# A change to a kernel

A Trainium2 kernel in raw Bass. Each change is traced through the code before it is run; then its result is given, and at the end why.

## The inputs

From the reference program:

~~~python
D_MODEL = 1024
BATCH = 1
SEQ = 2048
DEPTH = 1
D_MIX = D_MODEL
GLA_HEADS = 4
GLA_DV = 128
GLA_DK = 64
GLA_KEY = GLA_HEADS * GLA_DK
GLA_VAL = GLA_HEADS * GLA_DV
GATE_RANK = 16
GATE_TAU = 16.0
CHUNK = 64
CONV_CH = D_MIX - GLA_VAL
CONV_GROUPS = 8
CONV_W = 31
D_FF = 4 * D_MODEL
EPS = 1e-6
OFF_Q = 0
OFF_K = OFF_Q + GLA_KEY
OFF_V = OFF_K + GLA_KEY
OFF_G = OFF_V + GLA_VAL
OFF_A = OFF_G + GLA_VAL
OFF_C = OFF_A + GATE_RANK
D_IN = OFF_C + 2 * CONV_CH
kernel_name = "hybrid_gla_conformer_conv_block"
_drawn_inputs = setup_inputs
def setup_inputs(seed: int = 0) -> dict:
    key = jax.random.key(seed)
    ks = jax.random.split(key, 16)
    f32 = jnp.float32
    nrm = lambda k, shape, s: jax.random.normal(k, shape, f32) * s
    return {
        "x": jax.random.normal(ks[0], (BATCH, SEQ, D_MODEL), f32),
        "norm1_g": 1.0 + nrm(ks[1], (DEPTH, D_MODEL), 0.02),
        "w_in": nrm(ks[2], (DEPTH, D_MODEL, D_IN), D_MODEL ** -0.5),
        "w_gate_up": nrm(ks[3], (DEPTH, GATE_RANK, GLA_KEY), GATE_RANK ** -0.5),
        "b_gate": nrm(ks[4], (DEPTH, GLA_KEY), 0.1),
        "gla_norm_g": 1.0 + nrm(ks[5], (DEPTH, GLA_DV), 0.02),
        "conv_w": nrm(ks[6], (DEPTH, CONV_W, CONV_CH), CONV_W ** -0.5),
        "conv_b": nrm(ks[7], (DEPTH, CONV_CH), 0.02),
        "conv_norm_g": 1.0 + nrm(ks[8], (DEPTH, CONV_CH), 0.02),
        "conv_norm_b": nrm(ks[9], (DEPTH, CONV_CH), 0.02),
        "w_out": nrm(ks[10], (DEPTH, D_MIX, D_MODEL), D_MIX ** -0.5),
        "norm2_g": 1.0 + nrm(ks[11], (DEPTH, D_MODEL), 0.02),
        "w_mlp_in": nrm(ks[12], (DEPTH, D_MODEL, D_FF), D_MODEL ** -0.5),
        "w_mlp_out": nrm(ks[13], (DEPTH, D_FF, D_MODEL), D_FF ** -0.5),
        "final_norm_g": 1.0 + nrm(ks[14], (D_MODEL,), 0.02),
    }
def setup_inputs(seed=0):
    import zlib
    import numpy as np
    out = dict(_drawn_inputs(seed))
    spreads = {}
    factors = {'norm1_g': 2.837,
     'b_gate': 3.227,
     'gla_norm_g': 6.154,
     'conv_b': 12.181,
     'conv_norm_g': 46.253,
     'conv_norm_b': 46.171,
     'norm2_g': 9.822,
     'final_norm_g': 8.237}
    for name, (base, spread) in spreads.items():
        noise = np.random.default_rng([zlib.crc32(name.encode()), seed]).standard_normal(out[name].shape)
        drawn = base * np.exp(spread * noise) if base else spread * noise
        out[name] = __import__('jax').numpy.asarray(drawn.astype(out[name].dtype))
    for name, factor in factors.items():
        out[name] = (out[name] * factor).astype(out[name].dtype)
    return out
~~~

## The kernel

This version passes the check below. Parts that the changes do not touch are left out, as marked.

~~~python
from contextlib import ExitStack
import concourse.bass as bass
from concourse import mybir
F32 = mybir.dt.float32
F32R = mybir.dt.float32r
BF16 = mybir.dt.bfloat16
I32 = mybir.dt.int32
ALU = mybir.AluOpType
ACT = mybir.ActivationFunctionType
P = 128
D_MODEL = 1024
SEQ = 2048
HEADS = 4
DV = 128
DK = 64
KEY = HEADS * DK
VAL = HEADS * DV
RANK = 16
TAU = 16.0
CONV_CH = D_MODEL - VAL
CONV_GROUP = CONV_CH // 8
TAPS = 31
HALO = TAPS - 1
D_FF = 4 * D_MODEL
EPS = 1e-6
OFF_Q = 0
OFF_K = OFF_Q + KEY
OFF_V = OFF_K + KEY
OFF_G = OFF_V + VAL
OFF_A = OFF_G + VAL
OFF_C = OFF_A + RANK
KT = D_MODEL // P
BLK = 512
NB = SEQ // BLK
TT = BLK // P
CT = CONV_CH // P
PAIRS = HEADS // 2
LEVELS = [64, 32, 16, 8, 4, 2, 1]
NL = len(LEVELS)
NE = NL + 2
UNIT = 512
STAGES = 4
SLOTS = 4
CONV_UNITS = 2 * 2 * CT
FRONT_UNITS = CONV_UNITS + 2 * (KEY // P) * 2 + KT + 2 * HEADS
OUT_UNITS = 2 * KT
BLOCK_UNITS = FRONT_UNITS + OUT_UNITS
OUT_END = BLOCK_UNITS - CONV_UNITS
HALF = 1024
NH = SEQ // HALF
HT = HALF // P
FC = 256
FT = FC // P
NF = D_FF // FC
def three_products(nc, out, w_hi, w_lo, x_hi, x_lo, first, last):
    nc.tensor.matmul(out, w_hi, x_hi, start=first, stop=False)
    nc.tensor.matmul(out, w_hi, x_lo, start=False, stop=False)
    return nc.tensor.matmul(out, w_lo, x_hi, start=False, stop=last)
def block_steps(mix, nxt):
    before = (lambda *x: [x]) if mix else (lambda *x: [])
    unit = 0
    def take(name, arg, n):
        nonlocal unit
        unit += n
        return (name, arg, unit - n, n)
    s = [("x_load", 0), ("x_load", 1)] if nxt else []
    s += [("z",), take("qk", 0, 2), ("gate", 0)] + before("gn_mixed", 0) + [take("qk", 1, 2), ("gate", 1)]
    s += before("gn_mixed", 1) + [take("qk", 2, 2), ("decay",)] + before("gn_mixed", 2) + before("gn_mixed", 3)
    s += [("gla_expo", 0), take("qk", 3, 2)]
    fill = [take("v", 0, 1), ("gla_decayed", 0)] + [take("v", k, 1) for k in range(1, KT)] + [("v_done", unit - 1)]
    v_end = unit
    gates = [take("g", h, 2) for h in range(HEADS)]
    if nxt:
        gates[2:2] = [("x_norm", 0), ("x_norm", 1)]
        gates += [("x_tr", 0), ("x_load", 2), ("x_tr", 1), ("x_load", 3)]
    fill += gates
    prep = [("x_norm", 2), ("x_norm", 3)] if nxt else []
    if mix:
        half0 = [take("out", (0, k), 1) for k in range(KT)]
        fill += half0[:1] + prep[:1] + half0[1:2] + prep[1:] + half0[2:3] + [("res_load", 0)] + half0[3:]
        fill += [("out_done", 0, unit - 1)]
        prep = []
    fill += prep
    if nxt:
        fill += [("x_tr", 2), ("x_tr", 3)]
    if mix:
        half1 = [take("out", (1, k), 1) for k in range(KT)]
        fill += half1[:2] + [("store", 0)] + half1[2:4] + [("res_load", 1)] + half1[4:] + [("out_done", 1, unit - 1)]
    taps_end = unit
    if nxt:
        for j in range(CT):
            fill += [take("conv_gate", j, 2)]
            if j == 1:
                fill += before("store", 1)
            fill += [take("conv_in", j, 2)]
    elif mix:
        fill += [("store", 1)]
    end = unit
    start, span = (V_GLA, GLA_SPAN) if mix and nxt else (V_GLA, GLA_SPAN_SHORT)
    events = []
    for c in range(TT):
        o, r = start + span * c, span / 9
        events += [(o, ("gla_scores", c, 0)), (o, ("gla_select", c, 0))]
        if c + 1 < TT:
            events += [(o + 1 * r, ("gla_expo", c + 1))]
        events += [(o + 2 * r, ("gla_scores", c, 1)), (o + 2 * r, ("gla_select", c, 1))]
        if c + 1 < TT:
            events += [(o + 3.5 * r, ("gla_decayed", c + 1))]
        events += [(max(o + 4.5 * r, v_end + 0.5), ("gla_out", c))]
    last = events[-1][0]
    events += [(last + u, (n,)) for u, n in zip(GN_UNITS, ("gn_square", "gn_sum", "gn_rstd"))]
    cn = [("cn_mean", 0), ("cn_mean", 1), ("cn_var", 0), ("cn_var", 1)] + [("cn_mixed", j) for j in range(CT)]
    cn_units = CN_UNITS if nxt else [0] * len(cn)
    events += [(taps_end + u, e) for u, e in zip(cn_units, cn)]
    events.sort(key=lambda e: e[0])
    at = fill[0][2]
    filled = []
    for f in fill:
        while events and len(f) == 4 and events[0][0] <= at:
            filled.append(events.pop(0)[1])
        filled.append(f)
        if len(f) == 4:
            at += f[3]
    s += filled + [e for _, e in events]
    todo, steps, left = EARLY_TAPS, [], taps_end
    early_from = end - 2 * EARLY_STEPS
    for f in s:
        steps.append(f)
        if len(f) == 4:
            last = f[2] + f[3]
            if last <= taps_end:
                n = EARLY_TAPS + (ALL_TAPS - EARLY_TAPS) * last // left - todo
# ... lines 133 to 140 left out
def first_steps():
    s = []
    for j in range(CT):
        s += [("conv_gate", j, 4 * j, 2), ("conv_in", j, 4 * j + 2, 2)]
        if j >= CT - EARLY_STEPS // 2:
            k = j - (CT - EARLY_STEPS // 2)
            s += [("early_taps", k * 2 * EARLY_TAPS // EARLY_STEPS, 2 * EARLY_TAPS // EARLY_STEPS)]
    return s
def last_steps():
    s = [("gn_mixed", h) for h in range(HEADS)]
    s += [("res_load", 0)] + [("out", (0, k), k, 1) for k in range(KT)] + [("out_done", 0, KT - 1)]
    half1 = [("out", (1, k), KT + k, 1) for k in range(KT)]
    s += half1[:3] + [("store", 0), ("res_load", 1)] + half1[3:] + [("out_done", 1, 2 * KT - 1), ("store", 1)]
    return s
EARLY_STEPS = 2
EARLY_TAPS = 16
ALL_TAPS = TAPS * CT
V_GLA = 13
GLA_SPAN = 8
GLA_SPAN_SHORT = 5.5
GN_UNITS = [1, 3, 5]
CN_UNITS = [2, 4, 5, 6, 8, 9, 12, 14]
def mixer_block(nc, x, norm1_g, w_in, w_gate_up, b_gate, gla_norm_g, conv_w, conv_b,
                conv_norm_g, conv_norm_b, w_out, h_dram):
    with ExitStack() as ctx:
        def sb(name, shape, dt=F32):
            return ctx.enter_context(nc.sbuf_tensor(name, shape, dt))
        def sem(name):
            return ctx.enter_context(nc.semaphore(name))
        x_nat = sb("x_nat", [P, 2, D_MODEL])
        g1_row = sb("g1_row", [P, D_MODEL])
        ssq = sb("ssq", [P, TT])
        rstd = sb("rstd", [P, TT])
        neg_half = sb("neg_half", [P, 1])
# ... lines 175 to 198 left out
        o_sb = sb("o_sb", [P, HEADS, BLK])
# ... lines 200 to 204 left out
        gn_r = fac[:, 0:NE - 1, :, :].rearrange("p e a c -> p (e a c)").rearrange("p (h t) -> p h t", h=HEADS)
# ... lines 206 to 209 left out
        decay = sb("decay", [P, 2, PAIRS])
        qk = sb("qk", [P, PAIRS, P])
# ... lines 212 to 222 left out
        gn_col = sb("gn_col", [P, 1])
        acc = ctx.enter_context(nc.psum_tensor("acc", [P, 8, 512], F32))
# ... lines 225 to 234 left out
        x_norm = sem("x_norm")
# ... lines 236 to 253 left out
        cn_mean_pe, cn_dev, cn_sq, cn_var_pe, cn_rs, cn_n, cn_sig, cn_aff, cn_f, cn_hi, cn_lo = (
            sem(n) for n in ("cn_mean_pe", "cn_dev", "cn_sq", "cn_var_pe", "cn_rs", "cn_n",
                             "cn_sig", "cn_aff", "cn_f", "cn_hi", "cn_lo"))
        gn_sq, gn_sum_pe, gn_rs, gn_n, gn_f, gn_hi, gn_lo = (
            sem(n) for n in ("gn_sq", "gn_sum_pe", "gn_rs", "gn_n", "gn_f", "gn_hi", "gn_lo"))
# ... lines 259 to 273 left out
        FIRST = first_steps()
        START = block_steps(False, True)
        BODY = block_steps(True, True)
        END = block_steps(True, False)
        LAST = last_steps()
        def base(b):
            if isinstance(b, int) and b <= 0:
                return 0 if b < 0 else CONV_UNITS
            return b * BLOCK_UNITS if not (isinstance(b, int) and b == NB) else NB * BLOCK_UNITS - OUT_UNITS
        def run(eng, do):
            for s in FIRST:
                do(s, -1)
            for s in START:
                do(s, 0)
            with eng.Fori(1, NB - 1) as b:
                for s in BODY:
                    do(s, b)
            for s in END:
                do(s, NB - 1)
            for s in LAST:
                do(s, NB)
        LAST_UNIT = NB * BLOCK_UNITS
        assert all(n % STAGES == 0 for n in (CONV_UNITS, FRONT_UNITS, OUT_UNITS))
        LOWS = 2 * TT
        def first(b):
            return isinstance(b, int) and b <= 0
        def pair(step):
            return range(step[1] * 2, step[1] * 2 + 2)
        w_in_t = w_in.rearrange("(k p) e -> p k e", p=P)
# ... lines 303 to 318 left out
        STREAMS = [sources(steps) for steps in (FIRST, START, BODY, END, LAST)]
        assert [len(u) for u in STREAMS] == [CONV_UNITS, FRONT_UNITS, BLOCK_UNITS, OUT_END, OUT_UNITS]
        @block.sync
        def _(sp):
            def load(n, src, before):
                if before is not None:
                    sp.wait_ge(w_lo_ok, before)
                dst = w_raw[:, n % STAGES, :]
                if len(src.shape) == 3:
                    dst = dst.rearrange("p (k e) -> p k e", e=P)
                sp.dma_start(dst, src).then_inc(w_ld[n % STAGES], 16)
            def load_ahead(b, i):
                n = i + SLOTS + STAGES
                kind = 2 if not isinstance(b, int) else b + 1 if b < 1 else b
                if n < len(STREAMS[kind]):
                    src = STREAMS[kind][n]
                elif kind < 4:
                    src = STREAMS[kind + 1][n - len(STREAMS[kind])]
                else:
                    return
                load(n, src, base(b) + n - STAGES + 1)
            def x_load(b, t):
                if not (isinstance(b, int) and b == 0 and t < 2):
                    sp.wait_ge(xt_pe, b * 2 * TT + 2 * (t - 1))
                if isinstance(b, int):
                    src = x_t[:, b * TT + t, :]
                else:
                    src = x_t[:, bass.ds(b * TT + t, 1), :].rearrange("p a d -> p (a d)")
                sp.dma_start(x_nat[:, t % 2, :], src).then_inc(x_ld[t % 2], 16)
            def tok(ap, b, half):
                if isinstance(b, int):
                    return ap[:, b * TT:b * TT + TT, half * 512:half * 512 + 512]
                return ap[:, bass.ds(b * TT, TT), half * 512:half * 512 + 512]
            def res_load(m, half):
                sp.wait_ge(h_st, (m * 2 + half + 1) * 16)
                if half == 0:
                    sp.wait_ge(x_ssq, NB * TT if isinstance(m, int) else (m + 3) * TT)
                sp.dma_start(res[:, :, :], tok(x_t, m, half)).then_inc(res_ld, 16)
            def h_store(m, half):
                sp.wait_ge(sum_ok, m * LOWS + (half + 1) * TT)
                sp.dma_start(tok(h_t, m, half), res[:, :, :]).then_inc(h_st, 16)
# ... lines 360 to 365 left out
            for dst, src in ((bg_col, b_gate), (cb_col, conv_b), (cg_col, conv_norm_g), (cnb_col, conv_norm_b)):
                sp.dma_start(dst[:, :], src).then_inc(consts_ld, 16)
            sp.dma_start(gn_col[:, :], gla_norm_g).then_inc(h_st, 16)
            sp.dma_start(cw_col[:, :, :], conv_w).then_inc(consts_ld, 16)
            def do(step, b):
                name = step[0]
                if name in ("conv_gate", "conv_in", "qk", "g", "v", "out"):
                    for i in range(step[3]):
                        load_ahead(b, step[2] + i)
                elif name == "x_load":
                    x_load(b + 1, step[1])
                elif name == "res_load":
                    res_load(b - 1, step[1])
                elif name == "store":
                    h_store(b - 1, step[1])
# ... lines 381 to 389 left out
        def _(pool):
            n_made = [0]
            def mk(ins):
                n_made[0] += 1
                ins.then_inc(made, 1)
# ... lines 395 to 405 left out
            mk(nc.gpsimd.memset(u_sb[:, :, BLK:BLK + HALO], 0.0))
            pool.wait_ge(made, n_made[0])
            for g in range(P // CONV_GROUP):
                r = slice(g * CONV_GROUP, (g + 1) * CONV_GROUP)
                mk(nc.gpsimd.memset(mean_grp[r, r], 1.0 / CONV_GROUP))
                pool.wait_ge(made, n_made[0])
            mk(nc.gpsimd.affine_select(out=ident[:, :], in_=ident[:, :], compare_op=ALU.not_equal, fill=1.0,
                                       base=0, pattern=[[-1, P]], channel_multiplier=1))
            for lv, s in enumerate(LEVELS):
                m = lvl_mask[:, lv, :].rearrange("p (n s) -> p n s", s=s)
                n = P // (2 * s)
                mk(nc.gpsimd.affine_select(out=m, in_=m, compare_op=ALU.is_ge, fill=0.0, base=0,
                                           pattern=[[-2 * s, n], [0, s]], channel_multiplier=1))
            pool.wait_ge(made, n_made[0])
            for lv, s in enumerate(LEVELS):
                m = lvl_mask[:, lv, :].rearrange("p (n s) -> p n s", s=s)
# ... lines 422 to 425 left out
            def split_lo(g, slot, stage):
                pool.wait_ge(w_hi_ok, g + 1)
                nc.gpsimd.tensor_tensor(w_lo[:, slot, :], w_raw[:, stage, :], w_hi[:, slot, :].bitcast(F32),
                                        ALU.subtract).then_inc(w_lo_ok, 1)
            def split_next(b, i):
                n = i + SLOTS
                if isinstance(b, int) and base(b) + n >= LAST_UNIT:
                    return
                split_lo(base(b) + n, n % SLOTS, n % STAGES)
            def x_rs(b, t):
                pool.wait_ge(x_ssq, b * TT + t + 1)
                for i, (a, const, op) in enumerate(((ssq, inv_d, ALU.mult), (rstd, eps_col, ALU.add),
                                                    (rstd, neg_half, ALU.pow))):
                    if i > 0:
                        pool.wait_ge(x_rstd, (b * TT + t) * 3 + i)
                    nc.gpsimd.tensor_tensor(rstd[:, t:t + 1], a[:, t:t + 1], const[:, :], op).then_inc(x_rstd, 1)
            def do(step, b):
                name = step[0]
                if name in ("conv_gate", "conv_in", "qk", "g", "v", "out"):
                    for i in range(step[3]):
                        split_next(b, step[2] + i)
                elif name == "x_norm":
                    x_rs(b + 1, step[1])
                elif name == "gla_decayed":
                    c = step[1]
                    t = slice(c * P, (c + 1) * P)
                    pool.wait_ge(fac_ok, b * TT + c + 1)
                    if c == 0:
                        pool.wait_ge(qk_ok, b * 4 + 4)
                    if c > 0 or not first(b):
                        pool.wait_ge(score_pe, (b * TT + c) * PAIRS)
                        pool.wait_ge(kT_pe, b * TT + c)
                    if c > 1:
                        pool.wait_ge(o_pe, b * TT + c - 1)
                    elif not first(b):
                        pool.wait_ge(o_pe, b * TT + c - 1)
                    nc.gpsimd.tensor_tensor(k_end[:, :, :], k_sb[:, :, t], fac[:, NL, :, :], ALU.mult)
                    nc.gpsimd.tensor_tensor(q_in[:, c % 2, :, :], q_sb[:, :, t], fac[:, NL + 1, :, :], ALU.mult)
                    nc.gpsimd.tensor_tensor(qk[:, :, :], q_sb[:, :, t], k_sb[:, :, t], ALU.mult)
                    for lv, s in enumerate(LEVELS):
                        f4 = fac[:, lv, :, :].rearrange("p a (n h s) -> p a n h s", h=2, s=s)
                        k4 = k_sb[:, :, t].rearrange("p a (n h s) -> p a n h s", h=2, s=s)
                        q4 = q_sb[:, :, t].rearrange("p a (n h s) -> p a n h s", h=2, s=s)
                        o4 = ke[:, lv, :, :].rearrange("p a (n h s) -> p a n h s", h=2, s=s)
                        nc.gpsimd.tensor_tensor(o4[:, :, :, 0, :], k4[:, :, :, 0, :], f4[:, :, :, 0, :], ALU.mult)
                        ins = nc.gpsimd.tensor_tensor(qe[:, lv, :, :].rearrange("p a (n s) -> p a n s", s=s),
                                                      q4[:, :, :, 1, :], f4[:, :, :, 1, :], ALU.mult)
                    ins.then_inc(ke_ok, 1)
                elif name == "cn_var":
                    for j in pair(step):
                        pool.wait_ge(cn_rs, b * CT * 2 + 4 * step[1] + 3 + j % 2)
                        nc.gpsimd.tensor_tensor(y_sb[:, j, :], y_sb[:, j, :], nr[:, j, :], ALU.mult).then_inc(cn_n, 1)
                elif name == "cn_mixed":
                    j = step[1]
                    pool.wait_ge(cn_sig, b * CT + j + 1)
                    pool.wait_ge(cn_aff, b * CT + j + 1)
                    nc.gpsimd.tensor_tensor(y_sb[:, j, :], y_sb[:, j, :], nr[:, j, :], ALU.mult).then_inc(cn_f, 1)
                    pool.wait_ge(cn_hi, b * CT + j + 1)
                    nc.gpsimd.tensor_tensor(mix_lo[:, HEADS + j, :], y_sb[:, j, :],
                                            mix_hi[:, HEADS + j, :].bitcast(F32), ALU.subtract).then_inc(cn_lo, 1)
                elif name == "gn_mixed":
                    m, h = b - 1, step[1]
                    pool.wait_ge(gn_n, m * HEADS + h + 1)
                    nc.gpsimd.tensor_tensor(o_sb[:, h, :], o_sb[:, h, :], silu_g[:, h, :], ALU.mult).then_inc(gn_f, 1)
                    pool.wait_ge(gn_hi, m * HEADS + h + 1)
                    nc.gpsimd.tensor_tensor(mix_lo[:, h, :], o_sb[:, h, :],
                                            mix_hi[:, h, :].bitcast(F32), ALU.subtract).then_inc(gn_lo, 1)
            for t in range(TT):
# ... lines 494 to 498 left out
        def _(act):
            act.wait_ge(made, MADE)
            def split_hi(g, slot, stage, b, n):
                act.wait_ge(w_ld[stage], (stage_round(b, n) + 1) * 16)
                if not (isinstance(g, int) and g < SLOTS):
                    act.wait_ge(w_used, g - SLOTS + 1)
                nc.scalar.activation(w_hi[:, slot, :], w_raw[:, stage, :], ACT.Copy).then_inc(w_hi_ok, 1)
            def stage_round(b, n):
                if isinstance(b, int):
                    return (base(b) + n) // STAGES
                return b * (BLOCK_UNITS // STAGES) + n // STAGES
            def split_next(b, i):
                n = i + SLOTS
                if isinstance(b, int) and base(b) + n >= LAST_UNIT:
                    return
                split_hi(base(b) + n, n % SLOTS, n % STAGES, b, n)
            def x_sq(b, t):
                act.wait_ge(x_ld[t % 2], (b * 2 + t // 2 + 1) * 16)
                if not (first(b) and t == 0):
                    act.wait_ge(x_ssq, b * TT + t)
                if not first(b):
                    act.wait_ge(x_norm, (b - 1) * TT + t + 1)
                    if not (isinstance(b, int) and b == 1):
                        act.wait_ge(h_st, ((b - 2) * 2 + 1) * 16)
                nc.scalar.activation(junk, x_nat[:, t % 2, :], ACT.Square,
                                     accum_out=ssq[:, t:t + 1]).then_inc(x_ssq, 1)
            def xt_hi(b, t):
                for g in range(2):
                    act.wait_ge(xt_pe, b * 2 * TT + 2 * t + g + 1)
                    src = acc[:, X_BANKS[t][g], :].rearrange("p (k c) -> p k c", c=P)
                    nc.scalar.activation(xT_hi[:, g * 4:g * 4 + 4, t * P:(t + 1) * P], src,
                                         ACT.Copy).then_inc(xt_hi_ok, 1)
            def do(step, b):
# ... lines 532 to 560 left out
                elif name == "qk":
# ... lines 562 to 566 left out
                    nc.scalar.activation(dst, acc[:, QK_BANK[j], :], ACT.Copy,
                                         scale=DK ** -0.5 if j < PAIRS else 1.0).then_inc(qk_ok, 1)
                elif name == "v_done":
                    if not first(b):
                        act.wait_ge(upd_pe, b * TT)
                    for t in range(TT):
                        if t < TT - 1:
                            act.wait_ge(v_pe, b * (TT - 1) + t + 1)
                        else:
                            act.wait_ge(w_used, base(b) + step[1] + 1)
                        nc.scalar.activation(v_sb[:, t, :], acc[:, V_BANK[t], :], ACT.Copy).then_inc(v_ok, 1)
                elif name == "g":
                    j = step[1]
                    act.wait_ge(w_used, base(b) + step[2] + 2)
                    if j >= 2:
                        act.wait_ge(silu_ok, b * HEADS + j - 1)
                    else:
                        act.wait_ge(cum_ok, (b + 1) * PAIRS * TT)
                    nc.scalar.activation(sig[:, j % 2, :], acc[:, G_BANK[j], :], ACT.Sigmoid).then_inc(gsig_ok, 1)
                elif name == "x_norm":
                    x_sq(b + 1, step[1])
                elif name == "x_tr":
                    xt_hi(b + 1, step[1])
                elif name == "gla_expo":
                    c = step[1]
                    act.wait_ge(expo_ok, b * TT + c + 1)
                    if c > 1 or not first(b):
                        act.wait_ge(state_ok, (b * TT + c - 1) * HEADS)
                    nc.scalar.activation(decay[:, c % 2, :], cum[:, :, (c + 1) * P - 1], ACT.Exp, scale=1.0 / TAU)
                    nc.scalar.activation(fac[:, 0:NL + 1, :, :], fac[:, 0:NL + 1, :, :], ACT.Exp, scale=1.0 / TAU)
                    nc.scalar.activation(fac[:, NL + 1, :, :], cum[:, :, c * P:(c + 1) * P], ACT.Exp,
                                         scale=1.0 / TAU).then_inc(fac_ok, 1)
                elif name == "gla_scores" and step[2] == 0:
                    c = step[1]
                    act.wait_ge(kT_pe, b * TT + c + 1)
                    if c > 0 or not first(b):
# ... lines 603 to 605 left out
                elif name == "gla_out":
                    c = step[1]
                    act.wait_ge(o_pe, b * TT + c + 1)
                    if c == 0 and not first(b):
                        act.wait_ge(gn_lo, b * HEADS)
                    nc.scalar.activation(o_sb[:, :, c * P:(c + 1) * P], acc[:, 6, :].rearrange("p (h c) -> p h c", c=P),
                                         ACT.Copy).then_inc(o_ok, 1)
                elif name == "cn_mean":
                    for j in pair(step):
                        act.wait_ge(cn_dev, b * CT + j + 1)
                        nc.scalar.activation(nr[:, j, :], y_sb[:, j, :], ACT.Square).then_inc(cn_sq, 1)
                elif name == "cn_var":
                    for j in pair(step):
                        act.wait_ge(cn_var_pe, b * CT + j + 1)
                        nc.scalar.activation(nr[:, j, :], acc[:, CN_BANK[j], :], ACT.Ln,
                                             bias=eps_col[:, :]).then_inc(cn_rs, 1)
                    for j in pair(step):
                        act.wait_ge(cn_rs, b * CT * 2 + 4 * step[1] + 1 + j % 2)
                        nc.scalar.activation(nr[:, j, :], nr[:, j, :], ACT.Exp, scale=-0.5).then_inc(cn_rs, 1)
                elif name == "cn_mixed":
                    j = step[1]
                    act.wait_ge(cn_n, b * CT + j + 1)
                    nc.scalar.activation(nr[:, j, :], y_sb[:, j, :], ACT.Sigmoid, bias=cnb_col[:, j:j + 1],
                                         scale=cg_col[:, j:j + 1]).then_inc(cn_sig, 1)
                    act.wait_ge(cn_f, b * CT + j + 1)
                    if not first(b):
                        act.wait_ge(w_used, base(b) + OUT_END)
                    nc.scalar.activation(mix_hi[:, HEADS + j, :], y_sb[:, j, :], ACT.Copy).then_inc(cn_hi, 1)
                elif name == "gn_square":
                    act.wait_ge(ke_ok, (b + 1) * TT)
                    act.wait_ge(o_ok, (b + 1) * TT)
                    for h in range(HEADS):
                        nc.scalar.activation(gn_r[:, h, :], o_sb[:, h, :], ACT.Square).then_inc(gn_sq, 1)
                elif name == "gn_rstd":
                    for h in range(HEADS):
                        act.wait_ge(gn_sum_pe, b * HEADS + h + 1)
                        nc.scalar.activation(gn_r[:, h, :], acc[:, GN_BANK[h], :], ACT.Ln,
                                             bias=eps_col[:, :]).then_inc(gn_rs, 1)
                    for h in range(HEADS):
                        act.wait_ge(gn_rs, b * HEADS * 2 + h + 1)
                        nc.scalar.activation(gn_r[:, h, :], gn_r[:, h, :], ACT.Exp, scale=-0.5).then_inc(gn_rs, 1)
                elif name == "gn_mixed":
                    m, h = b - 1, step[1]
                    act.wait_ge(gn_f, m * HEADS + h + 1)
                    nc.scalar.activation(mix_hi[:, h, :], o_sb[:, h, :], ACT.Copy).then_inc(gn_hi, 1)
            for t in range(TT):
                x_sq(0, t)
                xt_hi(0, t)
            act.wait_ge(consts_ld, CONSTS)
            nc.scalar.activation(wz[:, :, 0, :], wz_raw[:, :, :], ACT.Copy).then_inc(wz_ok, 1)
            for g in range(SLOTS):
                split_hi(g, g, g, -1, g)
            run(act, do)
        @block.vector
        def _(dve):
            dve.wait_ge(made, MADE)
            dve.wait_ge(consts_ld, CONSTS)
            dve.wait_ge(h_st, 16)
            def carry_wait():
                nc.vector.tensor_copy(pace[:, :], one_col[:, :])
            def tap(m, i):
                a, k = divmod(i, 2 * TAPS)
                k, j = k // 2, 2 * a + k % 2
                if k == 0:
# ... lines 670 to 672 left out
                    nc.vector.tensor_scalar(y_sb[:, j, :], u_sb[:, j, 0:BLK], cw_col[:, j, 0:1],
                                            cb_col[:, j:j + 1], ALU.mult, ALU.add).then_inc(tap_ok, 1)
                else:
                    dve.wait_ge(tap_ok, m * ALL_TAPS + i - 1)
                    nc.vector.scalar_tensor_tensor(out=y_sb[:, j, :], in0=u_sb[:, j, k:k + BLK],
                                                   scalar=cw_col[:, j, k:k + 1], in1=y_sb[:, j, :],
                                                   op0=ALU.mult, op1=ALU.add).then_inc(tap_ok, 1)
            def x_nrm(b, t):
                dve.wait_ge(x_rstd, (b * TT + t + 1) * 3)
                nc.vector.scalar_tensor_tensor(out=x_nat[:, t % 2, :], in0=x_nat[:, t % 2, :],
                                               scalar=rstd[:, t:t + 1], in1=g1_row[:, :],
                                               op0=ALU.mult, op1=ALU.mult).then_inc(x_norm, 1)
            def xt_low(b, t):
                for g in range(2):
                    dve.wait_ge(xt_hi_ok, b * 2 * TT + 2 * t + g + 1)
                    src = acc[:, X_BANKS[t][g], :].rearrange("p (k c) -> p k c", c=P)
                    at = (slice(None), slice(g * 4, g * 4 + 4), slice(t * P, (t + 1) * P))
                    nc.vector.tensor_tensor(xT_lo[at], src, xT_hi[at].bitcast(F32), ALU.subtract).then_inc(low_ok, 1)
            def do(step, b):
                name = step[0]
                if name == "conv_in":
                    m, j = b + 1, step[1]
                    if not first(m):
                        dve.wait_ge(tap_ok, m * ALL_TAPS - (0 if j >= 2 else 2 * TAPS))
                    nc.vector.tensor_copy(u_sb[:, j, 0:HALO], u_sb[:, j, BLK:BLK + HALO]).then_inc(u_ok, 1)
                    dve.wait_ge(w_used, base(b) + step[2] + 2)
                    dve.wait_ge(csig_ok, m * CT + j + 1)
                    dve.wait_ge(u_ok, m * 2 * CT + 2 * j + 1)
                    nc.vector.tensor_tensor(u_sb[:, j, HALO:HALO + BLK], acc[:, 1, :], sig[:, j % 2, :],
                                            ALU.mult).then_inc(u_ok, 1)
                elif name == "taps" or name == "early_taps":
                    for i in range(step[1], step[1] + step[2]):
# ... lines 705 to 720 left out
                elif name == "g":
# ... lines 722 to 725 left out
                    nc.vector.tensor_tensor(silu_g[:, j, :], acc[:, G_BANK[j], :], sig[:, j % 2, :],
                                            ALU.mult).then_inc(silu_ok, 1)
                elif name == "x_norm":
                    x_nrm(b + 1, step[1])
# ... lines 730 to 741 left out
                elif name == "gla_expo":
                    c = step[1]
                    if c == 0:
                        dve.wait_ge(cum_ok, (b + 1) * 2 * TT)
                        if not first(b):
                            dve.wait_ge(gn_n, b * HEADS)
                    if c > 0 or not first(b):
                        dve.wait_ge(ke_ok, b * TT + c)
# ... lines 750 to 779 left out
                elif name == "gla_out":
# ... lines 781 to 784 left out
                    for h in range(HEADS):
                        a, r = h // 2, slice(h % 2 * DK, h % 2 * DK + DK)
                        nc.vector.scalar_tensor_tensor(out=state[r, h, :], in0=state[r, h, :],
                                                       scalar=decay[r, c % 2, a:a + 1],
                                                       in1=acc[r, 7, KEY + a * DV:KEY + (a + 1) * DV],
                                                       op0=ALU.mult, op1=ALU.add).then_inc(state_ok, 1)
                elif name == "cn_mean":
                    for j in pair(step):
                        dve.wait_ge(cn_mean_pe, b * CT + j + 1)
                        nc.vector.tensor_tensor(y_sb[:, j, :], y_sb[:, j, :], acc[:, CN_BANK[j], :],
                                                ALU.subtract).then_inc(cn_dev, 1)
                elif name == "cn_mixed":
                    j = step[1]
                    dve.wait_ge(cn_sig, b * CT + j + 1)
                    nc.vector.tensor_scalar(y_sb[:, j, :], y_sb[:, j, :], cg_col[:, j:j + 1], cnb_col[:, j:j + 1],
                                            ALU.mult, ALU.add).then_inc(cn_aff, 1)
                elif name == "gn_mixed":
                    m, h = b - 1, step[1]
                    dve.wait_ge(gn_rs, m * HEADS * 2 + HEADS + h + 1)
                    nc.vector.scalar_tensor_tensor(out=o_sb[:, h, :], in0=o_sb[:, h, :], scalar=gn_col[:, 0:1],
                                                   in1=gn_r[:, h, :], op0=ALU.mult, op1=ALU.mult).then_inc(gn_n, 1)
            for t in range(TT):
                x_nrm(0, t)
                xt_low(0, t)
            dve.wait_ge(wz_ok, 1)
            nc.vector.tensor_tensor(wz[:, :, 1, :], wz_raw[:, :, :], wz[:, :, 0, :].bitcast(F32),
                                    ALU.subtract).then_inc(wz_ok, 1)
            run(dve, do)
        @block.tensor
        def _(pe):
            pe.wait_ge(made, MADE)
            pe.wait_ge(consts_ld, CONSTS)
            def x_tr(b, t):
                pe.wait_ge(x_norm, b * TT + t + 1)
                free_banks_x(b, t)
                for g in range(2):
                    bank = X_BANKS[t][g]
                    for k in range(4):
                        kk = g * 4 + k
                        ins = nc.tensor.transpose(acc[:, bank, k * P:(k + 1) * P],
                                                  x_nat[:, t % 2, kk * P:(kk + 1) * P], ident[:, :])
                    ins.then_inc(xt_pe, 1)
            def free_banks_x(m, t):
                if t < 2:
                    if not first(m):
                        pe.wait_ge(*((v_ok, m * TT) if t == 0 else (silu_ok, m * HEADS)))
                elif isinstance(m, int) and m < 2:
                    pe.wait_ge(low_ok, m * LOWS + (4 if t == 2 else 2))
                else:
                    pe.wait_ge(sum_ok, (m - 1) * LOWS - TT)
            def weights(b, i):
                pe.wait_ge(w_lo_ok, base(b) + i + 1)
            def column_tile(step, b, bank):
                for i in range(2):
                    n = step[2] + i
                    weights(b, n)
                    for k in range(4):
                        kk = i * 4 + k
                        c = slice(k * P, (k + 1) * P)
                        ins = three_products(nc, acc[:, bank, :], w_hi[:, n % SLOTS, c], w_lo[:, n % SLOTS, c],
                                             xT_hi[:, kk, :], xT_lo[:, kk, :], kk == 0, kk == KT - 1)
                    ins.then_inc(w_used, 1)
            def do(step, b):
# ... lines 848 to 890 left out
                elif name == "v":
                    k = step[1]
                    if k == 0:
                        pe.wait_ge(qk_ok, b * 4 + 4)
                        if not first(b):
                            pe.wait_ge(cn_rs, b * CT * 2)
                    weights(b, step[2])
                    slot = step[2] % SLOTS
# ... lines 899 to 955 left out
                elif name == "cn_var":
                    if step[1] > 0:
                        pe.wait_ge(cn_rs, b * CT * 2 + 2)
                    else:
                        pe.wait_ge(cn_dev, (b + 1) * CT)
# ... lines 961 to 964 left out
                elif name == "gla_scores":
# ... lines 966 to 968 left out
                    if c == 0 and a == 0:
                        if not first(b):
                            pe.wait_ge(gn_rs, b * HEADS * 2)
                    else:
                        pe.wait_ge(probs_ok, ((b * TT + c) * PAIRS + a) * (NL + 1))
# ... lines 974 to 1018 left out
CONSTS = 16 * (1 + 1 + 2 + 4 + 1)
MADE = 12 + P // CONV_GROUP + 1 + 2 * NL
QK_BANK = [1, 1, 1, 0]
G_BANK = [1, 0, 1, 0]
X_BANKS = [(4, 5), (0, 1), (0, 1), (4, 5)]
OUT_BANK = [(4, 5, 0, 1), (0, 1, 4, 5)]
V_BANK = [1, 0, 4, 5]
GN_BANK = [2, 3, 6, 7]
CN_BANK = [4, 5, 4, 5]
def mlp_block(nc, h_dram, norm2_g, w_mlp_in, w_mlp_out, final_norm_g, out):
    with ExitStack() as ctx:
        def sb(name, shape, dt=F32):
            return ctx.enter_context(nc.sbuf_tensor(name, shape, dt))
        def sem(name):
            return ctx.enter_context(nc.semaphore(name))
# ... lines 1034 to 1052 left out
        ps = ctx.enter_context(nc.psum_tensor("ps", [P, 8, 512], F32))
# ... lines 1054 to 1074 left out
        NG = HT * 2
        NT = HT * 2
        def up_n(half, f):
            return f * 4 + (half + 1) * NT
        def add_n(half, f):
            return f * NG + (half + 1) * NT
# ... lines 1081 to 1096 left out
                def step_weights(f):
                    for i in range(2 * FT):
                        if half > 0 or not isinstance(f, int):
                            sp.wait_ge(m_lo_ok, (f + half * NF - 1) * 2 * FT + i + 1)
                        if i < FT:
                            src = w1_t[:, :, bass.ds(f * FC + i * P, P)]
                            dst = raw[:, i, :].rearrange("p (k c) -> p k c", c=P)
                        else:
                            src = w2_t[:, bass.ds(f * FT + i - FT, 1), :].rearrange("p a d -> p (a d)")
                            dst = raw[:, i, :]
                        sp.dma_start(dst, src).then_inc(m_ld[i], 16)
# ... lines 1108 to 1114 left out
        @block.gpsimd
        def _(pool):
            nc.gpsimd.memset(m_neg_half[:, :], -0.5)
            nc.gpsimd.memset(m_eps[:, :], EPS)
            nc.gpsimd.memset(m_inv_d[:, :], 1.0 / D_MODEL)
            nc.gpsimd.memset(m_ident[:, :], 0.0).then_inc(m_made, 1)
            pool.wait_ge(m_made, 1)
            nc.gpsimd.affine_select(out=m_ident[:, :], in_=m_ident[:, :], compare_op=ALU.not_equal, fill=1.0,
                                    base=0, pattern=[[-1, P]], channel_multiplier=1).then_inc(m_made, 1)
            def row_rstd(ready, done, n, t):
                pool.wait_ge(ready, n + 1)
                for i, (a, const, op) in enumerate(((m_ssq, m_inv_d, ALU.mult), (m_rstd, m_eps, ALU.add),
                                                    (m_rstd, m_neg_half, ALU.pow))):
                    if i > 0:
                        pool.wait_ge(done, 3 * n + i)
                    nc.gpsimd.tensor_tensor(m_rstd[:, t:t + 1], a[:, t:t + 1], const[:, :], op).then_inc(done, 1)
            for half in range(NH):
                for t in range(HT):
                    if half > 0:
                        pool.wait_ge(fin_ok, (half - 1) * HT + t + 1)
                    row_rstd(sq_ok, rs_ok, half * HT + t, t)
                with pool.Fori(half * NF, (half + 1) * NF) as f:
                    for i in range(2 * FT):
                        pool.wait_ge(m_hi_ok, f * 2 * FT + i + 1)
                        nc.gpsimd.tensor_tensor(m_lo[:, i, :], raw[:, i, :], m_hi[:, i, :].bitcast(F32),
                                                ALU.subtract).then_inc(m_lo_ok, 1)
                for t in range(HT):
                    pool.wait_ge(hn_ok, half * HT + t + 1)
                    row_rstd(fsq_ok, frs_ok, half * HT + t, t)
        @block.scalar
        def _(act):
            def split_hi(f, i):
                act.wait_ge(m_ld[i], (f + 1) * 16)
                nc.scalar.activation(m_hi[:, i, :], raw[:, i, :], ACT.Copy).then_inc(m_hi_ok, 1)
            def ff(half, f, i):
                act.wait_ge(up_pe, up_n(half, f) + i + 1)
                if i == 0:
                    act.wait_ge(add_ok, add_n(half, f))
                nc.scalar.activation(relu[:, i, :], ps[:, i, :], ACT.Relu).then_inc(relu_ok, 1)
            def ff_high(f, i):
                t, q = i // 2, i % 2
                act.wait_ge(sqr_ok, f * 4 + i + 1)
                nc.scalar.activation(ff_hi[:, t, q * 512:(q + 1) * 512], relu[:, i, :], ACT.Copy).then_inc(ff_hi_ok, 1)
# ... lines 1158 to 1193 left out
        def _(dve):
            dve.wait_ge(rows_ld, 32)
            for half in range(NH):
                for t in range(HT):
# ... lines 1198 to 1201 left out
                    nc.vector.scalar_tensor_tensor(out=hn[:, t % 2, :], in0=h_sb[:, t, :], scalar=m_rstd[:, t:t + 1],
                                                   in1=g2_row[:, :], op0=ALU.mult, op1=ALU.mult).then_inc(hn_ok, 1)
                    for g in range(2):
                        dve.wait_ge(relu_ok, half * NF * 4 + 2 * n + g + 1)
# ... lines 1206 to 1208 left out
                with dve.Fori(half * NF, (half + 1) * NF) as f:
                    for i in range(4):
                        t, q = i // 2, i % 2
                        dve.wait_ge(relu_ok, up_n(half, f) + i + 1)
                        nc.vector.tensor_tensor(relu[:, i, :], relu[:, i, :], relu[:, i, :], ALU.mult).then_inc(sqr_ok, 1)
                        dve.wait_ge(ff_hi_ok, f * 4 + i + 1)
                        c = slice(q * 512, (q + 1) * 512)
# ... lines 1216 to 1222 left out
                for t in range(HT):
                    n = half * HT + t
                    dve.wait_ge(frs_ok, 3 * (n + 1))
                    nc.vector.scalar_tensor_tensor(out=h_sb[:, t, :], in0=h_sb[:, t, :], scalar=m_rstd[:, t:t + 1],
                                                   in1=gf_row[:, :], op0=ALU.mult, op1=ALU.mult).then_inc(fin_ok, 1)
        @block.tensor
        def _(pe):
# ... lines 1230 to 1274 left out
def hybrid_block(nc, x, norm1_g, w_in, w_gate_up, b_gate, gla_norm_g, conv_w, conv_b, conv_norm_g,
                 conv_norm_b, w_out, norm2_g, w_mlp_in, w_mlp_out, final_norm_g, out):
    h_dram = nc.dram_tensor("h_dram", [SEQ, D_MODEL], F32).ap()
    mixer_block(nc, x, norm1_g, w_in, w_gate_up, b_gate, gla_norm_g, conv_w, conv_b, conv_norm_g,
                conv_norm_b, w_out, h_dram)
    mlp_block(nc, h_dram, norm2_g, w_mlp_in, w_mlp_out, final_norm_g, out)
_INS = ["x", "norm1_g", "w_in", "w_gate_up", "b_gate", "gla_norm_g", "conv_w", "conv_b", "conv_norm_g",
        "conv_norm_b", "w_out", "norm2_g", "w_mlp_in", "w_mlp_out", "final_norm_g"]
_PER_CHANNEL = ["b_gate", "gla_norm_g", "conv_w", "conv_b", "conv_norm_g", "conv_norm_b"]
def kernel(**inputs):
# ... lines 1285 to 1289 left out
    for name in _INS:
# ... lines 1291 to 1297 left out
        args.append(nc.dram_tensor(f"in_{name}", a.shape, mybir.dt.from_np(a.dtype), kind="ExternalInput").ap())
    out = nc.dram_tensor("out_h", [SEQ, D_MODEL], F32, kind="ExternalOutput").ap()
# ... lines 1300 to 1303 left out
~~~

## The check

Each version is built for the chip and then run in the instruction-level simulator with its race detector on. The run must end, and the outputs must be finite and agree with the reference within bounds. A version can fail by a data race, a semaphore race, a deadlock, NaN or inf, wrong values, a read of memory that it has not written, or a refusal by the build. The simulator fills memory that was never written with NaN and refuses most reads of bytes that still belong to an earlier tile. The race detector takes semaphore waits and drains, with what follows from them, as order. Queue order serves between TensorE's matmuls and transposes, except in the row-tile case below; on another engine it does not order a compute instruction's write after an earlier compute instruction's read, whatever the distance. It also counts as data races, when nothing orders them, two engines on one PSUM bank and 32-partition quadrant, reads included; two matmuls from different row tiles of one tiling mode into one bank and quadrant; and two Pool instructions in which different Q7 cores both read or both write the same 16 partitions, the cores being counted from each operand's start partition. A wait on an engine's compute instruction covers its earlier compute instructions. Most reads of SBUF or PSUM bytes last written under another tensor's name are refused, padding included.

## Change 1, to the kernel above

~~~diff
--- before.py
+++ after.py
@@ -64,20 +64,22 @@
         unit += n
         return (name, arg, unit - n, n)
     s = [("x_load", 0), ("x_load", 1)] if nxt else []
-    s += [("z",), take("qk", 0, 2), ("gate", 0)] + before("gn_mixed", 0) + [take("qk", 1, 2), ("gate", 1)]
-    s += before("gn_mixed", 1) + [take("qk", 2, 2), ("decay",)] + before("gn_mixed", 2) + before("gn_mixed", 3)
-    s += [("gla_expo", 0), take("qk", 3, 2)]
-    fill = [take("v", 0, 1), ("gla_decayed", 0)] + [take("v", k, 1) for k in range(1, KT)] + [("v_done", unit - 1)]
+    s += [("z",), take("qk", 0, 2), ("gate", 0), take("qk", 1, 2), ("gate", 1)] + before("gn_mixed", 0)
+    s += [("decay",), take("qk", 2, 2)] + before("gn_mixed", 1) + [take("qk", 3, 2), ("gla_expo", 0), ("gla_factors", 0)]
+    s += before("gn_mixed", 2)
+    fill = [take("v", 0, 1), ("gla_decayed", 0)] + before("gn_mixed", 3) + [take("v", k, 1) for k in range(1, KT)] + [("v_done", unit - 1)]
     v_end = unit
     gates = [take("g", h, 2) for h in range(HEADS)]
     if nxt:
-        gates[2:2] = [("x_norm", 0), ("x_norm", 1)]
+        gates[1:1] = [("x_sq", 0)]
+        gates[3:3] = [("x_norm", 0), ("x_sq", 1)]
+        gates[6:6] = [("x_norm", 1)]
         gates += [("x_tr", 0), ("x_load", 2), ("x_tr", 1), ("x_load", 3)]
     fill += gates
-    prep = [("x_norm", 2), ("x_norm", 3)] if nxt else []
+    prep = [("x_sq", 2), ("x_norm", 2), ("x_sq", 3), ("x_norm", 3)] if nxt else []
     if mix:
         half0 = [take("out", (0, k), 1) for k in range(KT)]
-        fill += half0[:1] + prep[:1] + half0[1:2] + prep[1:] + half0[2:3] + [("res_load", 0)] + half0[3:]
+        fill += half0[:1] + prep[:1] + half0[1:2] + prep[1:3] + half0[2:3] + [("res_load", 0)] + prep[3:] + half0[3:]
         fill += [("out_done", 0, unit - 1)]
         prep = []
     fill += prep
@@ -100,17 +102,20 @@
     events = []
     for c in range(TT):
         o, r = start + span * c, span / 9
+        if c + 1 < TT:
+            events += [(o, ("gla_expo", c + 1))]
         events += [(o, ("gla_scores", c, 0)), (o, ("gla_select", c, 0))]
         if c + 1 < TT:
-            events += [(o + 1 * r, ("gla_expo", c + 1))]
+            events += [(o + 1 * r, ("gla_factors", c + 1))]
         events += [(o + 2 * r, ("gla_scores", c, 1)), (o + 2 * r, ("gla_select", c, 1))]
         if c + 1 < TT:
             events += [(o + 3.5 * r, ("gla_decayed", c + 1))]
         events += [(max(o + 4.5 * r, v_end + 0.5), ("gla_out", c))]
     last = events[-1][0]
     events += [(last + u, (n,)) for u, n in zip(GN_UNITS, ("gn_square", "gn_sum", "gn_rstd"))]
-    cn = [("cn_mean", 0), ("cn_mean", 1), ("cn_var", 0), ("cn_var", 1)] + [("cn_mixed", j) for j in range(CT)]
-    cn_units = CN_UNITS if nxt else [0] * len(cn)
+    cn = [("cn_mean", 0), ("cn_mean", 1), ("cn_var", 0), ("cn_var", 1)]
+    cn += [("cn_rstd",)] + [("cn_mixed", j) for j in range(CT)]
+    cn_units = CN_UNITS if nxt else [0.2] * len(cn)
     events += [(taps_end + u, e) for u, e in zip(cn_units, cn)]
     events.sort(key=lambda e: e[0])
     at = fill[0][2]
@@ -158,8 +163,8 @@
 V_GLA = 13
 GLA_SPAN = 8
 GLA_SPAN_SHORT = 5.5
-GN_UNITS = [1, 3, 5]
-CN_UNITS = [2, 4, 5, 6, 8, 9, 12, 14]
+GN_UNITS = [0.5, 2, 3.6]
+CN_UNITS = [2, 4, 5, 6, 7, 8, 9, 11, 13]
 def mixer_block(nc, x, norm1_g, w_in, w_gate_up, b_gate, gla_norm_g, conv_w, conv_b,
                 conv_norm_g, conv_norm_b, w_out, h_dram):
     with ExitStack() as ctx:
@@ -444,7 +449,7 @@
                 if name in ("conv_gate", "conv_in", "qk", "g", "v", "out"):
                     for i in range(step[3]):
                         split_next(b, step[2] + i)
-                elif name == "x_norm":
+                elif name == "x_sq":
                     x_rs(b + 1, step[1])
                 elif name == "gla_decayed":
                     c = step[1]
@@ -471,9 +476,9 @@
                         ins = nc.gpsimd.tensor_tensor(qe[:, lv, :, :].rearrange("p a (n s) -> p a n s", s=s),
                                                       q4[:, :, :, 1, :], f4[:, :, :, 1, :], ALU.mult)
                     ins.then_inc(ke_ok, 1)
-                elif name == "cn_var":
-                    for j in pair(step):
-                        pool.wait_ge(cn_rs, b * CT * 2 + 4 * step[1] + 3 + j % 2)
+                elif name == "cn_rstd":
+                    for j in range(CT):
+                        pool.wait_ge(cn_rs, b * CT * 2 + CT + j + 1)
                         nc.gpsimd.tensor_tensor(y_sb[:, j, :], y_sb[:, j, :], nr[:, j, :], ALU.mult).then_inc(cn_n, 1)
                 elif name == "cn_mixed":
                     j = step[1]
@@ -583,11 +588,11 @@
                     else:
                         act.wait_ge(cum_ok, (b + 1) * PAIRS * TT)
                     nc.scalar.activation(sig[:, j % 2, :], acc[:, G_BANK[j], :], ACT.Sigmoid).then_inc(gsig_ok, 1)
-                elif name == "x_norm":
+                elif name == "x_sq":
                     x_sq(b + 1, step[1])
                 elif name == "x_tr":
                     xt_hi(b + 1, step[1])
-                elif name == "gla_expo":
+                elif name == "gla_factors":
                     c = step[1]
                     act.wait_ge(expo_ok, b * TT + c + 1)
                     if c > 1 or not first(b):
@@ -619,8 +624,9 @@
                         act.wait_ge(cn_var_pe, b * CT + j + 1)
                         nc.scalar.activation(nr[:, j, :], acc[:, CN_BANK[j], :], ACT.Ln,
                                              bias=eps_col[:, :]).then_inc(cn_rs, 1)
-                    for j in pair(step):
-                        act.wait_ge(cn_rs, b * CT * 2 + 4 * step[1] + 1 + j % 2)
+                elif name == "cn_rstd":
+                    for j in range(CT):
+                        act.wait_ge(cn_rs, b * CT * 2 + j + 1)
                         nc.scalar.activation(nr[:, j, :], nr[:, j, :], ACT.Exp, scale=-0.5).then_inc(cn_rs, 1)
                 elif name == "cn_mixed":
                     j = step[1]
@@ -636,11 +642,12 @@
                     act.wait_ge(o_ok, (b + 1) * TT)
                     for h in range(HEADS):
                         nc.scalar.activation(gn_r[:, h, :], o_sb[:, h, :], ACT.Square).then_inc(gn_sq, 1)
-                elif name == "gn_rstd":
+                elif name == "gn_sum":
                     for h in range(HEADS):
                         act.wait_ge(gn_sum_pe, b * HEADS + h + 1)
                         nc.scalar.activation(gn_r[:, h, :], acc[:, GN_BANK[h], :], ACT.Ln,
                                              bias=eps_col[:, :]).then_inc(gn_rs, 1)
+                elif name == "gn_rstd":
                     for h in range(HEADS):
                         act.wait_ge(gn_rs, b * HEADS * 2 + h + 1)
                         nc.scalar.activation(gn_r[:, h, :], gn_r[:, h, :], ACT.Exp, scale=-0.5).then_inc(gn_rs, 1)
@@ -648,9 +655,11 @@
                     m, h = b - 1, step[1]
                     act.wait_ge(gn_f, m * HEADS + h + 1)
                     nc.scalar.activation(mix_hi[:, h, :], o_sb[:, h, :], ACT.Copy).then_inc(gn_hi, 1)
-            for t in range(TT):
-                x_sq(0, t)
-                xt_hi(0, t)
+            for t in range(TT + 1):
+                if t < TT:
+                    x_sq(0, t)
+                if t > 0:
+                    xt_hi(0, t - 1)
             act.wait_ge(consts_ld, CONSTS)
             nc.scalar.activation(wz[:, :, 0, :], wz_raw[:, :, :], ACT.Copy).then_inc(wz_ok, 1)
             for g in range(SLOTS):
@@ -798,14 +807,16 @@
                     dve.wait_ge(cn_sig, b * CT + j + 1)
                     nc.vector.tensor_scalar(y_sb[:, j, :], y_sb[:, j, :], cg_col[:, j:j + 1], cnb_col[:, j:j + 1],
                                             ALU.mult, ALU.add).then_inc(cn_aff, 1)
-                elif name == "gn_mixed":
-                    m, h = b - 1, step[1]
-                    dve.wait_ge(gn_rs, m * HEADS * 2 + HEADS + h + 1)
-                    nc.vector.scalar_tensor_tensor(out=o_sb[:, h, :], in0=o_sb[:, h, :], scalar=gn_col[:, 0:1],
-                                                   in1=gn_r[:, h, :], op0=ALU.mult, op1=ALU.mult).then_inc(gn_n, 1)
-            for t in range(TT):
-                x_nrm(0, t)
-                xt_low(0, t)
+                elif name == "gn_rstd":
+                    for h in range(HEADS):
+                        dve.wait_ge(gn_rs, b * HEADS * 2 + HEADS + h + 1)
+                        nc.vector.scalar_tensor_tensor(out=o_sb[:, h, :], in0=o_sb[:, h, :], scalar=gn_col[:, 0:1],
+                                                       in1=gn_r[:, h, :], op0=ALU.mult, op1=ALU.mult).then_inc(gn_n, 1)
+            for t in range(TT + 1):
+                if t < TT:
+                    x_nrm(0, t)
+                if t > 0:
+                    xt_low(0, t - 1)
             dve.wait_ge(wz_ok, 1)
             nc.vector.tensor_tensor(wz[:, :, 1, :], wz_raw[:, :, :], wz[:, :, 0, :].bitcast(F32),
                                     ALU.subtract).then_inc(wz_ok, 1)
~~~

### Trace

1. The hunks, in order.
 - Step list: `gn_mixed` is re-spaced, `decay` moves before qk 2, and the ACT half of `gla_expo` becomes `gla_factors`. `x_norm` is split into `x_sq` and `x_norm`.
 - Events: `gla_expo(c+1)` goes ahead of `gla_scores(c,0)`, and a `cn_rstd` event is added. `GN_UNITS` and `CN_UNITS` change.
 - Pool: `x_rs` moves to `x_sq`, and the `cn_n` products move to `cn_rstd` with new `cn_rs` counts.
 - ACT: names change, the Ln passes are separated from the Exp passes (`cn_rs`, `gn_rs`), and the prologue is skewed.
 - DVE: the `gn_n` product on `o_sb` moves from the next block's `gn_mixed` to this block's `gn_rstd`, and the prologue is skewed.

2. List construction. The qk units stay 0, 2, 4, 6 and v starts at 8, so `fill[0][2]` is 8 and `v_end` is 16. `("v_done", unit - 1)` is evaluated after the v takes. The gates become g0, x_sq0, g1, x_norm0, x_sq1, g2, x_norm1, g3. Take order and weight streams are unchanged, so the `STREAMS` lengths hold. `("cn_rstd",)` has length 1, and neither of its handlers uses `step[1]`.

3. Does `cn_rs` still count correctly? Each block now gives Ln 0..3 as +1..+4 and Exp 0..3 as +5..+8. Exp waits `b*CT*2 + j + 1`, its own Ln. Pool waits `b*CT*2 + CT + j + 1`, its own Exp. PE `cn_var` 1 waits `+2`, the Ln reads of banks 4 and 5 for pair 0, which is still exact. PE `v` waits `b*CT*2`, everything earlier. ACT is the only incrementer, so no different increments can meet a wait. ACT's Sigmoid overwrites `nr[j]` only after `cn_n` for that j. The counts agree.

4. Does the DVE group-norm product now race on `o_sb` or `gn_r`? It waits `gn_rs >= b*8 + 4 + h + 1`, that head's Exp. ACT's Square reads of `o_sb` and the gla_out copies are earlier on ACT, and a wait covers earlier instructions. Pool `gn_mixed` waits `gn_n >= m*4 + h + 1` with m = b-1, so b = 0 gives counts 1..4, used in block 1. Block 3 gives 13..16, used by `last_steps`. No count is missing.

5. `gn_r` is `fac` levels 0..7 under another view. DVE `gla_expo` 0 writes `fac` in the next block after `gn_n >= b*HEADS`, now met by the previous block. ACT's Exp precedes `gn_n`, and the DVE reads of `gn_r` finish with it. So `fac` is free although Pool's `gn_mixed` has not run, because Pool reads only `o_sb` and `silu_g` there.

6. Could late `gn_mixed` 2 and 3 be overtaken? `o_sb` is next written by ACT `gla_out` 0, which waits `gn_lo >= b*HEADS`. Its event is at 17 in BODY and 16.5 in END, after `gn_mixed` 3, which stands just past unit 8. `gn_mixed` 3 follows `gla_decayed` 0 on Pool; that needs `fac_ok` from `gla_factors` 0, earlier on ACT. `mix_hi[:, h]` is rewritten after an ACT wait in the prior block, `w_used >= base(b) + OUT_END`, in `cn_mixed`. There is no cycle and no early write.

7. `gla_expo(c+1)` before `gla_select(c,0)` on DVE: it waits `ke_ok >= b*TT + c + 1`, that is `gla_decayed(c)`, placed in the previous span. That one needs scores of c-1, whose DVE selects come before this `gla_expo`. Trip c = 0 needs `gla_decayed` 0, after v0; c = 2 needs `gla_decayed` 2, listed at o_1 + 3.5r. ACT `gla_factors` waits `expo_ok`, and `fac[:, NL + 1]` is freed through that chain since DVE already waited on `ke_ok`. `decay[:, c % 2]` keeps its `state_ok` wait. No deadlock follows here.

8. x path in BODY: `x_sq` for b+1 waits `x_ld`, its predecessor's `x_ssq`, `x_norm` of the previous block and `h_st`. `rstd[:, t]` is rewritten by Pool after `x_ssq`, which follows DVE's old read through ACT's `x_norm` wait. `res_load` half 0 waits `x_ssq >= (m+3)*TT`: for b = 1, m = 0, that is 12, the fourth `x_sq` of block 2. `prep[1:3]` puts x_sq 3 before that `res_load`, and x_load 3 is earlier on SP. `prep[3:]`, x_norm 3, comes after and has nothing waiting on it before x_tr 3.

9. Prologue: ACT runs sq0, sq1, hi0, sq2, hi1, sq3, hi2, hi3. sq2 needs x_load 2, which waits `xt_pe >= 2`; sq3 needs `xt_pe >= 4`. PE's x_tr 1 has no bank wait when first. x_tr 2 waits `low_ok >= 4`: DVE low1 follows nrm2 and needs hi1, and ACT issues hi1 after sq2. x_tr 3 waits `low_ok >= 2`. Every dependency points backward. The part of SP's prologue left out is not changed by the diff.

10. Event positions: BODY has gla_out 3 at 41 and GN at 41.5, 43, 44.6. CN falls at 42, 44, 45, 46, 47, 48, 49, 51, 53, against conv takes at 40..54. `cn_mixed` 0 and 1 still precede the early taps, which start at 52. In START `cn_mixed` lands at 32, 33, 35, 37 and early taps start at 36. END appends its CN events after the last out. ACT's Ln on banks 2, 3, 6, 7 waits `gn_sum_pe`, and the next scores wait `gn_rs >= b*8`.

11. `decay` moving before qk 2 touches bodies that are left out, on ACT and DVE. The printed waits on `cum_ok` and `qk_ok` are still met by earlier steps. Their inner waits and any scratch views cannot be settled from the printed lines.

12. Weighing: no fault follows from the printed code. The riskiest new access is DVE's early product over `o_sb` and `gn_r`, closed by `dve.wait_ge(gn_rs, b * HEADS * 2 + HEADS + h + 1)` and, for the reuse of `fac`, by `dve.wait_ge(gn_n, b * HEADS)`. What doubt remains lies in the unseen `gate` and `decay` bodies. A pass is forecast.

Verdict before the run: it passes the check (chance of passing: 84 in 100).

### Result

The version passed the check.

## Why change 1 passed

A near version deadlocked:

~~~text
DeadlockException: Deadlock detected!
simulate(): machine quiescent with 15 timeline(s) still parked — deadlock:
  Core 0: ACT waits for an instruction of its own.
  The program has branches, so an instruction said to be still to come may never run.
  Core 0: ACT is stuck at I-1989 (Activation, kernel.py:653): gn_rs (Sem146) is 0 and must be >= 1. ACT I-1989 (Activation, kernel.py:653) would add 1, but ACT is
~~~

From that version to this one:

~~~diff
--- before.py
+++ after.py
@@ -113,7 +113,7 @@
         events += [(max(o + 4.5 * r, v_end + 0.5), ("gla_out", c))]
     last = events[-1][0]
-    events += [(last + u, (n,)) for u, n in zip(GN_UNITS, ("gn_square", "gn_sum"))]
+    events += [(last + u, (n,)) for u, n in zip(GN_UNITS, ("gn_square", "gn_sum", "gn_rstd"))]
     cn = [("cn_mean", 0), ("cn_mean", 1), ("cn_var", 0), ("cn_var", 1)]
-    cn += [("cn_rstd",), ("gn_rstd",)] + [("cn_mixed", j) for j in range(CT)]
+    cn += [("cn_rstd",)] + [("cn_mixed", j) for j in range(CT)]
     cn_units = CN_UNITS if nxt else [0.2] * len(cn)
     events += [(taps_end + u, e) for u, e in zip(cn_units, cn)]
@@ -164,6 +164,6 @@
 GLA_SPAN = 8
 GLA_SPAN_SHORT = 5.5
-GN_UNITS = [0.5, 2]
-CN_UNITS = [2, 4, 5, 6, 7, 8, 9, 10, 12, 14]
+GN_UNITS = [0.5, 2, 3.6]
+CN_UNITS = [2, 4, 5, 6, 7, 8, 9, 11, 13]
 def mixer_block(nc, x, norm1_g, w_in, w_gate_up, b_gate, gla_norm_g, conv_w, conv_b,
                 conv_norm_g, conv_norm_b, w_out, h_dram):
~~~

`gn_rstd` could most easily have broken. The change splits group norm on ACT: `gn_sum` now issues the Ln passes that add the first four to `gn_rs`, and `gn_rstd` waits `act.wait_ge(gn_rs, b * HEADS * 2 + h + 1)`. ACT issues in list order, so `gn_sum` must come first in every list, START included.

The line `zip(GN_UNITS, ("gn_square", "gn_sum", "gn_rstd"))` with `GN_UNITS = [0.5, 2, 3.6]` keeps all three on the anchor `last`. START has `taps_end` 24 and span 5.5, so `last` = 13 + 16.5 + 2.75 = 32.25 and the steps fall at 32.75, 34.25 and 35.85. BODY gives 41.5, 43 and 44.6.

The near version hung `("gn_rstd",)` on `taps_end`, sixth in the `cn` list, with unit 8. In BODY that is 48, after `gn_sum` at 43. In START it is 32, before `gn_sum` at 34.25, so ACT waits for an Ln further down its own queue. The message agrees: `gn_rs` is 0 and must be >= 1, which is b = 0, h = 0, and ACT waits for an instruction of its own. The rule comes from the code and the message.

On a chip. No chip run of this version is shown, and a pass in the simulator leaves that open.

The trace in hindsight. The forecast was right. No step's conclusion is false. Step 5 is wrong in one detail: it says that Pool reads only `o_sb` and `silu_g` in `gn_mixed`, but the second instruction there also reads `mix_hi`; its finding on `fac` stands. Steps 3 to 5 recount the split semaphores correctly: the conv norm's Exp for tile j needs its own Ln, the early product for head h needs that head's Exp, and the new `gn_n` counts run 1..4 for block 0 to 13..16 for block 3.

Step 10 comes nearest to the deciding point but tests it only in BODY (41.5, 43, 44.6). For START it lists only `cn_mixed` and the early taps, so the list in which the near version hung, in this version with group norm at 32.75, 34.25 and 35.85, was not checked. Step 12 named the `o_sb` and `gn_r` product as the riskiest access instead.

Step 11 left the unseen `gate` and `decay` bodies open; the pass settles that doubt for the simulator.

To carry over. When a step is split so that its second half waits, on the same engine, for the first half's increments, compute both positions in every generated step list, the shortened first one included. Positions counted from different anchors can swap order in one list only.
